# A change to a kernel

A Trainium2 kernel in raw Bass. Each change is traced through the code before it is run; then its result is given, and at the end why.

## The inputs

From the reference program:

~~~python
D_MODEL = 1024
BATCH = 1
SEQ = 128
DEPTH = 2
DEC_BATCH = 1
DEC_SEQ = 256
PAST_LEN = 128
GRID_W = 64
ROPE_BASE = 10000.0
EPS = 1e-6
Q_BLOCK = 128
N_ATTN = (DEPTH + 1) // 2
N_SSD = DEPTH // 2
A_HEADS = 4
A_DQK = 64
A_DV = 2 * A_DQK
A_QK_W = A_HEADS * 2 * A_DQK
A_V_W = A_HEADS * A_DV
B_HEADS = 4
B_NOPE = 128
B_ROPE = 64
B_DQK = B_NOPE + B_ROPE
B_DV = 128
B_Q_LORA = 384
B_KV_LORA = 256
ATTN_SPLITS = (A_QK_W, 2 * A_QK_W, 2 * A_QK_W + A_V_W, 2 * A_QK_W + A_V_W + B_Q_LORA,
               2 * A_QK_W + A_V_W + B_Q_LORA + B_KV_LORA)
ATTN_IN = 2 * A_QK_W + A_V_W + B_Q_LORA + B_KV_LORA + B_ROPE
ATTN_OUT = A_HEADS * A_DV + B_HEADS * B_DV
SSD_DI = 2 * D_MODEL
SSD_P = 64
SSD_H = SSD_DI // SSD_P
SSD_N = 128
SSD_G = 4
SSD_CONV = 3
SSD_CHUNK = 128
SSD_CONV_DIM = SSD_DI + 2 * SSD_G * SSD_N
SSD_IN = SSD_DI + SSD_CONV_DIM + 2 * SSD_H
SSD_SPLITS = (SSD_DI, SSD_DI + SSD_CONV_DIM)
XBC_SPLITS = (SSD_DI, SSD_DI + SSD_G * SSD_N)
N_EXPERTS = 16
TOP_K = 2
~~~

The reference program's inputs, by name, type and shape:

~~~text
x_prompt: float32 [1, 128, 1024]
x_sample: float32 [1, 256, 1024]
cache_a_k: float32 [1, 1, 128, 4, 2, 64]
cache_a_v: float32 [1, 1, 128, 4, 128]
cache_b_ckv: float32 [1, 1, 128, 256]
cache_b_krope: float32 [1, 1, 128, 64]
state_ssd: float32 [1, 1, 2, 32, 64, 128]
c: float32 [1, 1024]
c_ctx: float32 [1024]
mod_w: float32 [2, 1024, 6144]
mod_b: float32 [2, 6144]
norm1_g: float32 [2, 1024]
norm2_g: float32 [2, 1024]
attn_w_in: float32 [1, 1024, 2240]
a_qk_g: float32 [1, 2, 64]
a_lambda: float32 [1, 4, 64]
a_sub_g: float32 [1, 128]
b_qa_g: float32 [1, 384]
b_wq_up: float32 [1, 384, 768]
b_kva_g: float32 [1, 256]
b_wkv_up: float32 [1, 256, 1024]
b_qk_g: float32 [1, 2, 192]
attn_w_out: float32 [1, 1024, 1024]
ssd_w_in: float32 [1, 1024, 5184]
ssd_conv_w: float32 [1, 3, 3072]
ssd_conv_b: float32 [1, 3072]
ssd_dt_bias: float32 [1, 2, 32]
ssd_a_log: float32 [1, 2, 32]
ssd_d: float32 [1, 32]
ssd_norm_g: float32 [1, 2048]
ssd_w_out: float32 [1, 2048, 1024]
router_w: float32 [1024, 16]
router_bias: float32 [16]
moe_w_in: float32 [2, 16, 1024, 512]
moe_w_out: float32 [2, 16, 256, 1024]
shared_w_in: float32 [2, 1024, 512]
shared_w_out: float32 [2, 256, 1024]
~~~

## The kernel

This version passes the check below. Parts that the changes do not touch are left out, as marked.

~~~python
from contextlib import ExitStack
import numpy as np
import concourse.bass as bass
from concourse import mybir
F32 = mybir.dt.float32
F32R = mybir.dt.float32r
ALU = mybir.AluOpType
ACT = mybir.ActivationFunctionType
AX = mybir.AxisListType
P = 128
D = 1024
KC = D // P
# ... lines 13 to 15 left out
TILES = NTOK // P
# ... lines 17 to 28 left out
PAST = slice(128, 256)
# ... lines 30 to 33 left out
SSD_G = 4
XCH = 16
PIECE = 2048
RAW = 3
SPL = 3
JOB_BANKS = 6
# ... lines 40 to 45 stand in the diff
MOD_GROUPS = PIECE // 512
MOD_W = 2 * PIECE // P
D_EXP = 256
PER_GRP = NEXP // NGRP
# ... lines 50 to 54 left out
def expert_order():
    def up(i):
        return [f"u{i}_{part}" for part in range(UP_PARTS)]
    def down(i):
        return [f"d{i}_{part}" for part in range(DOWN_PARTS)]
# ... lines 60 to 66 left out
_VEC = [("c", 16), ("norm_g", 64), ("gq_a", 1), ("gk_a", 1), ("sub_g", 1), ("bqa_g", 3), ("bkva_g", 2),
        ("gq_bn", 1), ("gq_br", 1), ("gk_bn", 1), ("gk_br", 1), ("rbias", 16),
        ("conv_w", 72), ("conv_b", 24), ("ssd_d", 16), ("ssd_g", 16), ("dt_bias", 64), ("a_log", 64),
        ("router", 128)]
_KONST = [("ident", 128), ("ones", 128), ("eps", 1), ("one", 1), ("rank16", 16), ("rank4", 4)]
# ... lines 72 to 101 left out
def plan_jobs():
# ... lines 103 to 106 left out
    for u in range(len(UNITS) + 2):
        if u < len(UNITS):
            names += [f"S{u}_0", f"S{u}_1"] if UNITS[u][0] == "A" else [f"S{u}_0"]
        if turned_at(u) is not None:
            names.append(f"turn{turned_at(u)}")
        if u >= 2:
            names.append(f"W{u - 2}")
        if 0 <= u - SUM_AT < HEADS:
            names.append(f"N_o{u - SUM_AT}")
# ... lines 116 to 136 left out
    for hg in range(2 * SSD_G):
# ... lines 138 to 151 left out
JOB, BANK_OF = plan_jobs()
# ... lines 153 to 193 left out
def build(nc, inp, out):
    ctx = ExitStack()
    with ctx:
# ... lines 197 to 200 left out
            def put(self, name, shape, dt=F32):
                t = nc.alloc_sbuf_tensor_at(name, [P] + shape, dt, offset=self.at)
                self.at += (int(np.prod(shape)) * 4 + 31) // 32 * 32
                assert self.at <= self.end, (name, self.at)
                return t
# ... lines 206 to 288 left out
        xf = mz.put("xf", [XCH, NTOK])
# ... lines 290 to 292 left out
        bc = mz.put("bc", [8, NTOK])
        kssd = mz.put("kssd", [KSSD_W])
        dts_at = mz.at
        dts = mz.put("dts", [8, TILES * 64])
# ... lines 297 to 301 left out
        mk = Map(mz.at)
        s0 = mk.put("s0", [2, 512])
        s1a = mk.put("s1a", [512])
        s1b = nc.alloc_sbuf_tensor_at("s1b", [P, 512], F32, offset=dts_at + TILES * 64 * 4)
# ... lines 306 to 319 stand in the diff
        squares = [sq, sq, msq, ysq]
        bank = [ctx.enter_context(nc.psum_tensor(f"bank{i}", [P, 512], F32)) for i in range(8)]
        acs_dram = nc.dram_tensor("acs_rows", [64, NTOK], F32).ap()
        def sem(name):
            return ctx.enter_context(nc.semaphore(name))
        raw_in = [sem(f"raw_in{i}") for i in range(RAW)]
        hi_done, lo_done, mod_used = sem("hi_done"), sem("lo_done"), sem("mod_used")
        jobs_done = sem("jobs_done")
        bank_taken = [sem(f"bank_taken{i}") for i in range(JOB_BANKS)]
        tables_in, x_in, katt_in, cache_in, kssd_in = (
            sem("tables_in"), sem("x_in"), sem("katt_in"), sem("cache_in"), sem("kssd_in"))
        silc_zero, silc_ready = sem("silc_zero"), sem("silc_ready")
        modrow_ready, mod_turned, mod_ready = sem("modrow_ready"), sem("mod_turned"), sem("mod_ready")
        cos_done = sem("cos_done")
        rstd_ready, xr_ready = sem("rstd_ready"), sem("xr_ready")
        sq_ready, sq_used, h32_ready, hhi_ready, hlo_ready = (
            sem("sq_ready"), sem("sq_used"), sem("h32_ready"), sem("hhi_ready"), sem("hlo_ready"))
        dve_step = sem("dve_step")
        lam_in, lam_prod, lam_exp = sem("lam_in"), sem("lam_prod"), sem("lam_exp")
        asq_ready, rms_ready, roped = sem("asq_ready"), sem("rms_ready"), sem("roped")
        nmax_ready, w_ready = sem("nmax_ready"), sem("w_ready")
        o_done, o_taken, osq_ready, o_normed, ohi_ready, olo_ready = (
            sem("o_done"), sem("o_taken"), sem("osq_ready"), sem("o_normed"), sem("ohi_ready"), sem("olo_ready"))
        rhi_ready, rlo_ready, member_ready, groups_ready, place_ready, kmoe_in = (
            sem("rhi_ready"), sem("rlo_ready"), sem("member_ready"), sem("groups_ready"), sem("place_ready"),
            sem("kmoe_in"))
        hid_hi_ready, hid_lo_ready = sem("hid_hi_ready"), sem("hid_lo_ready")
        class LoopSems:
            def __init__(self, layer):
                def own(name):
                    return sem(f"{name}_{layer}")
# ... lines 351 to 362 left out
        y_zeroed = sem("y_zeroed")
        def block_count(eng):
            return eng.value_load(blk_grp[0:1, BLOCK_COLS:BLOCK_COLS + 1], min_val=MIN_BLOCKS, max_val=MAX_BLOCKS)
        def last_block(eng):
            return eng.value_load(blk_grp[0:1, BLOCK_COLS + 1:BLOCK_COLS + 2], min_val=MIN_BLOCKS - 1,
# ... lines 368 to 381 stand in the diff
        def v(name, i=0, n=None):
            a, b = VEC[name]
            return vec[:, a + i:(a + i + n if n else b)]
        def k(name, i=0, n=None):
            a, b = KONST[name]
            return kon[:, a + i:(a + i + n if n else b)]
# ... lines 388 to 396 left out
        def finished(eng, job):
            eng.wait_ge(jobs_done, job + 1)
        def taken(eng, job):
            b, before = BANK_OF[job]
            eng.wait_ge(bank_taken[b], before + 1)
# ... lines 402 to 408 left out
        def bk(job):
            return bank[BANK_OF[job][0]]
# ... lines 411 to 416 left out
        def _(sp):
# ... lines 418 to 427 left out
            def moe(layer):
# ... lines 429 to 431 left out
                for slot in range(SLOTS):
                    sp.sem_inc(ls.e_lo[slot], 1)
# ... lines 434 to 453 left out
        def _(pool):
            def low_part(q):
                pool.wait_ge(hi_done, q + 1)
                pos = AT[SPLITS[q]]
                pool.tensor_tensor(wlo[:, q % SPL, :], raw[:, pos % RAW, :], whi[:, q % SPL, :].bitcast(F32),
                                   ALU.subtract).then_inc(lo_done, 1)
            def moe(layer):
# ... lines 461 to 465 left out
                with pool.Fori(0, block_count(pool)) as it:
                    for j in range(GRP_UNITS):
                        if by_pool(j):
                            pool.wait_ge(ls.e_hi, it * GRP_UNITS + (j + 1))
                            pool.tensor_tensor(unit(wlo, j), unit(raw, j), unit(whi, j).bitcast(F32),
                                               ALU.subtract).then_inc(ls.e_lo[j % SLOTS], 1)
            nlow = [0]
            def low_to(name):
                while nlow[0] <= SPLIT_NO[name]:
                    low_part(nlow[0])
                    nlow[0] += 1
# ... lines 477 to 482 left out
            low_to("bqc2kr")
            scaled_x(0)
            low_to("va_hi")
            cos2 = ka("cos").unsqueeze(1).to_broadcast([P, 2, NLAT])
            pool.wait_ge(katt_in, 16)
            for i, tgt in enumerate(rope_targets(q_a, k_a, q_br, k_br)):
                finished(pool, JOB[f"rope{i}"])
                pool.tensor_tensor(tgt, tgt, cos2, ALU.mult).then_inc(cos_done, 1)
            low_to("sb0")
            scaled_x(1)
            low_to("sd0")
            moe(0)
# ... lines 495 to 525 stand in the diff
                                   ALU.subtract).then_inc(ylo_ready, 1)
            low_to("sb1")
            scaled_x(3)
            low_to("sd1")
            moe(1)
        @block.scalar
        def _(act):
# ... lines 533 to 550 left out
            def norm(phase, x_jobs):
# ... lines 552 to 559 left out
                took(act.activation(rstd[:, :], bk(n)[:, 0:NTOK], ACT.Sqrt, bias=k("eps"), scale=1.0 / D), n)
# ... lines 561 to 580 left out
            act.activation(lam[:, 2:4], lam[:, 0:2], ACT.Exp).then_inc(lam_exp, 1)
# ... lines 582 to 590 left out
            def b(job, w=NTOK):
                return bk(JOB[job])[:, 0:w]
# ... lines 593 to 652 left out
            for u in range(len(UNITS) + 2):
                if u < len(UNITS):
# ... lines 655 to 659 left out
                    for i in range(2 if kind == "A" else 1):
                        job = JOB[f"S{u}_{i}"]
                        took(act.activation(e_sb[:, u % 2, i, 0:nk], bk(job)[:, 0:nk], ACT.Exp,
                                            bias=stat[:, u % 2, i:i + 1], scale=1.0,
# ... lines 664 to 676 left out
                if 0 <= u - ROOT_AT < HEADS:
# ... lines 678 to 684 left out
                    took(act.activation(ars[:, i % 3, 0:NTOK], bk(n)[:, 0:NTOK], ACT.Sqrt, bias=k("eps"),
                                        scale=1.0 / P), n)
# ... lines 687 to 698 left out
            def moe(layer, x_jobs):
# ... lines 700 to 750 left out
                def result_hi(it):
                    act.wait_ge(ls.e_used[(GRP_UNITS - 1) % SLOTS], it * SLOT_USES + (1 + SLOT_USES))
                    for half in range(2):
                        act.copy(yhi_e[:, bass.ds(it, 1), half * 512:(half + 1) * 512],
                                 bank[Y_BANK + half][:, :].unsqueeze(1)).then_inc(ls.y_hi_ready, 1)
# ... lines 756 to 788 left out
                for slot in range(SLOTS):
                    act.sem_inc(ls.e_used[slot], 1)
# ... lines 791 to 812 left out
            took(act.copy(acsT[0:64, :], bk(n)[0:64, 0:NTOK]), n)
            act.activation(dts[:, 7, 0:64], v("a_log"), ACT.Exp).then_inc(dt_exp, 1)
            def conv_in(job, i):
# ... lines 816 to 818 left out
                act.copy(cv[:, i % 2, 1:1 + NPROMPT], bk(job)[:, 0:NPROMPT])
                took(act.copy(cv[:, i % 2, 2 + NPROMPT:2 + NTOK], bk(job)[:, NPROMPT:NTOK]), job)
            def conv_silu(i, dst, c):
                act.wait_ge(conv_ready, i + 1)
                bias = v("conv_b", c, 1)
                act.activation(dst[:, 0:NPROMPT], ct[:, i % 2, 0:NPROMPT], ACT.Silu, bias=bias)
                act.activation(dst[:, NPROMPT:NTOK], ct[:, i % 2, NPROMPT + 1:NTOK + 1], ACT.Silu,
                               bias=bias).then_inc(conv_out, 1)
            act.wait_ge(pads_ready, 1)
            chunk = [(JOB[f"bc{i}"], bc[:, i, :], XCH + i) for i in range(8)]
            chunk += [(JOB[f"xs{i}"], xf[:, i, :], i) for i in range(XCH)]
# ... lines 830 to 835 left out
            act.activation(dts[:, 2, :], dts[:, 1, :], ACT.Exp, scale=-1.0).then_inc(dt_exp, 1)
            act.wait_ge(dt_biased, 2)
            act.activation(dts[:, 5, :], dts[:, 3, :], ACT.Ln).then_inc(dt_ln, 1)
# ... lines 839 to 847 left out
            act.activation(dts[:, 6, :], bk(n)[:, 192:384], ACT.Exp)
            took(act.copy(dts[:, 5, :], bk(n)[:, 0:192]), n)
            n = JOB["cs1"]
            finished(act, n)
            took(act.activation(dts[:, 3, :], bk(n)[:, 0:192], ACT.Exp), n)
            conv_step(4)
            conv_step(5)
            split_to("xsw0")
            n = JOB["csT"]
            finished(act, n)
# ... lines 858 to 863 stand in the diff
                split_to(f"xsw{i + 1}" if i < 7 else "zw0")
                conv_step(8 + 2 * i)
                conv_step(9 + 2 * i)
            conv_step(24)
            for i in range(8):
                split_to(f"zw{i + 1}" if i < 7 else "sow0")
                for c in (2 * i, 2 * i + 1):
                    n = JOB[f"z{c}"]
                    finished(act, n)
                    took(act.activation(z[:, c, :], bk(n)[:, 0:NTOK], ACT.Silu), n)
# ... lines 874 to 886 stand in the diff
                    act.wait_ge(s0_decayed, 2 * (hg - 1))
                act.dma_start(s0[:, hg % 2, :].rearrange("p (r c) -> p r c", r=2),
                              inp["s0T"][:, :, hg * 256:(hg + 1) * 256]).then_inc(s0_in[hg % 2], 16)
            act.wait_ge(acs_out, 16)
# ... lines 891 to 893 left out
            fetch_rows(1)
            def turned_out(hg):
                if hg % 2 == 0:
                    n = JOB[f"bt{hg // 2}"]
# ... lines 898 to 926 stand in the diff
                        out_of(f"st{hg}_0", (pf[:, :], bk(JOB[f"st{hg}_0"])[:, 0:512]))
                        taken(act, JOB[f"st{hg}_0"])
                        for dr in range(2):
                            act.dma_start(out["new_s"][:, dr, hg * 256:(hg + 1) * 256],
                                          pf[:, dr * 256:(dr + 1) * 256]).then_inc(pf_out, 16)
                    if t == 1 and hg + 1 < 2 * SSD_G:
                        turned_out(hg + 1)
                        fetch_state(hg + 1)
            act.wait_ge(y_ready, 2 * SSD_G * TILES)
            def group_squares(g):
                for c in range(4 * g, 4 * g + 4):
# ... lines 938 to 941 left out
                    act.activation(ysq[:, c % 2, :], xf[:, c, :], ACT.Square).then_inc(ysq_ready, 1)
            group_squares(0)
            for g in range(SSD_G):
# ... lines 945 to 948 left out
                took(act.activation(yrs[:, g % 2, :], bk(n)[:, 0:NTOK], ACT.Sqrt, bias=k("eps"), scale=1.0 / 512), n)
                if g + 1 < SSD_G:
                    group_squares(g + 1)
                for c in range(4 * g, 4 * g + 4):
                    act.wait_ge(yn_ready, c + 1)
                    act.copy(yhi[:, c, :], xf[:, c, :]).then_inc(yhi_ready, 1)
            for i in range(3, KC):
                split_to(f"sow{i}")
            split_to("sa1")
            act.wait_ge(pf_out, 32 * 2 * SSD_G)
            moe(1, JOB["so0"])
        @block.vector
        def _(dve):
# ... lines 962 to 967 left out
            def add_mod(layer, s):
                in_core = (layer, s) in CORE_SETS
                job = JOB[f"turn{CORE_SETS.index((layer, s))}"] if in_core else None
                from_bank = bk(job) if in_core else bank[TURN_BANK]
# ... lines 972 to 991 left out
            def norm(phase):
                layer, which = divmod(phase, 2)
                for kc in range(KC + 1):
                    if kc < KC:
# ... lines 996 to 998 left out
                        for cls, (a, e) in enumerate(CLASSES):
# ... lines 1000 to 1003 left out
                    if kc >= 1:
                        dve.wait_ge(hhi_ready, KC * phase + kc)
                        dve.tensor_tensor(hlo[:, kc - 1, :], normed(phase, kc - 1), hhi[:, kc - 1, :].bitcast(F32),
                                          ALU.subtract).then_inc(hlo_ready, 1)
# ... lines 1008 to 1119 left out
            def out_lo(h):
                dve.wait_ge(ohi_ready, h + 1)
                dve.tensor_tensor(hlo[:, h, :], o_sb[:, h, :], hhi[:, h, :].bitcast(F32), ALU.subtract).then_inc(
# ... lines 1123 to 1125 left out
            for u in range(len(UNITS) + 1):
# ... lines 1127 to 1137 left out
                if u >= 1:
# ... lines 1139 to 1142 left out
                    st = stat[:, w % 2, :]
# ... lines 1144 to 1149 left out
                    if kind == "A":
# ... lines 1151 to 1155 left out
                        dve.scalar_tensor_tensor(w_sb[:, w % 2, 0:nk], e_sb[:, w % 2, 0, 0:nk], st[:, 4:5],
                                                 e_sb[:, w % 2, 1, 0:nk], ALU.mult, ALU.subtract).then_inc(w_ready, 1)
# ... lines 1158 to 1275 left out
            def moe(layer):
# ... lines 1277 to 1279 left out
                dve.tensor_tensor(rlo[:, :, :], v("router").rearrange("p (k e) -> p k e", e=NEXP),
                                  rhi[:, :, :].bitcast(F32), ALU.subtract).then_inc(rlo_ready, 1)
# ... lines 1282 to 1289 left out
                for c in range(2):
                    dve.wait_ge(hid_hi_ready, 2 * layer + c + 1)
                    dve.tensor_tensor(hidlo[:, c, :], p2[:, c, :], hidhi[:, c, :].bitcast(F32),
                                      ALU.subtract).then_inc(hid_lo_ready, 1)
# ... lines 1294 to 1305 left out
                def low_e(it, j):
                    if not by_pool(j):
                        dve.wait_ge(ls.e_hi, it * GRP_UNITS + (j + 1))
                        dve.tensor_tensor(unit(wlo, j), unit(raw, j), unit(whi, j).bitcast(F32),
                                          ALU.subtract).then_inc(ls.e_lo[j % SLOTS], 1)
# ... lines 1311 to 1315 left out
                def turned_lo(it, i):
                    dve.wait_ge(ls.ht_hi_ready, it * PER_GRP + (i + 1))
                    dve.tensor_tensor(ht_lo[:, i % 2, :, :], bank[T_BANK + i % 2][:, 0:2 * P].rearrange(
                        "p (c t) -> p c t", c=2), ht_hi[:, i % 2, :, :].bitcast(F32), ALU.subtract).then_inc(
                        ls.ht_lo_ready, 1)
                def result_lo(it):
                    for half in range(2):
                        part = (slice(None), bass.ds(it, 1), slice(half * 512, (half + 1) * 512))
                        dve.wait_ge(ls.y_hi_ready, it * 2 + (half + 1))
                        dve.tensor_tensor(ylo_e[part], bank[Y_BANK + half][:, :].unsqueeze(1), yhi_e[part].bitcast(F32),
                                          ALU.subtract).then_inc(ls.y_lo_ready, 1)
                def one_block(it, last):
                    dve.tensor_copy(gate_now[:, :].unsqueeze(1), gates[:, bass.ds(it, 1), :]).then_inc(ls.gate_ready, 1)
# ... lines 1329 to 1371 left out
                for kc in range(KC):
                    residual(JOB[f"comb{layer}_{kc}"], layer, 5, kc)
# ... lines 1374 to 1389 left out
            took(dve.tensor_tensor(dts[:, 0, :].rearrange("p (t d) -> p t d", t=TILES),
                                   bk(n)[:, 0:192].rearrange("p (t d) -> p t d", t=TILES),
                                   v("dt_bias").unsqueeze(1).to_broadcast([P, TILES, 64]), ALU.add), n)
            taken(dve, n)
            dve.scalar_tensor_tensor(dts[:, 1, :], dts[:, 0, :], -1.0, dts[:, 0, :], ALU.mult, ALU.max).then_inc(
                dt_biased, 1)
            dve.wait_ge(dt_exp, 2)
            dve.tensor_scalar(dts[:, 3, :], dts[:, 2, :], 1.0, None, ALU.add).then_inc(dt_biased, 1)
            dve.wait_ge(dt_biased, 2)
            step(dve.tensor_scalar(dts[:, 4, :], dts[:, 3, :], -1.0, None, ALU.add))
            settle()
            step(dve.tensor_scalar(dts[:, 1, :], dts[:, 4, :], 0.0, None, ALU.is_equal))
            settle()
            step(dve.tensor_tensor(dts[:, 4, :], dts[:, 4, :], dts[:, 1, :], ALU.add))
            settle()
            step(dve.reciprocal(dts[:, 4, :], dts[:, 4, :]))
            dve.wait_ge(dt_ln, 1)
            step(dve.tensor_tensor(dts[:, 5, :], dts[:, 5, :], dts[:, 1, :], ALU.add))
            settle()
            step(dve.tensor_tensor(dts[:, 5, :], dts[:, 5, :], dts[:, 4, :], ALU.mult))
            settle()
            step(dve.tensor_tensor(dts[:, 5, :], dts[:, 5, :], dts[:, 2, :], ALU.mult))
            settle()
            step(dve.scalar_tensor_tensor(dts[:, 0, :], dts[:, 0, :], 0.0, dts[:, 5, :], ALU.max, ALU.add))
            settle()
            step(dve.tensor_scalar(dts[:, 7, 0:64], dts[:, 7, 0:64], -1.0, None, ALU.mult))
            settle()
            dve.tensor_tensor(dts[:, 1, :].rearrange("p (t d) -> p t d", t=TILES),
                              dts[:, 0, :].rearrange("p (t d) -> p t d", t=TILES),
                              dts[:, 7, 0:64].unsqueeze(1).to_broadcast([P, TILES, 64]), ALU.mult).then_inc(dt_ready, 1)
            def conv(i):
                job, c = (JOB[f"bc{i}"], XCH + i) if i < 8 else (JOB[f"xs{i - 8}"], i - 8)
                taken(dve, job)
                if i >= 2:
                    dve.wait_ge(conv_out, i - 1)
                w = NTOK + 1
                t = ct[:, i % 2, 0:w]
                step(dve.tensor_scalar(t, cv[:, i % 2, 0:w], v("conv_w", c, 1), None, ALU.mult))
                settle()
                step(dve.scalar_tensor_tensor(t, cv[:, i % 2, 1:1 + w], v("conv_w", 24 + c, 1), t, ALU.mult, ALU.add))
                settle()
                dve.scalar_tensor_tensor(t, cv[:, i % 2, 2:2 + w], v("conv_w", 48 + c, 1), t, ALU.mult,
                                         ALU.add).then_inc(conv_ready, 1)
            for i in range(4):
# ... lines 1434 to 1454 stand in the diff
                n = JOB[f"cb{g}"]
                finished(dve, n)
                if g:
                    dve.wait_ge(seg_masked, 12 * g)
                c3 = bk(n)[:, 0:NTOK].rearrange("p (t l) -> p t l", t=TILES)
                dve.tensor_tensor(cbm[:, 0, :, :], c3, ks("upto").unsqueeze(1).to_broadcast([P, TILES, P]), ALU.mult)
                took(dve.tensor_tensor(cbm[:, 1, :, :], c3, ks("since").unsqueeze(1).to_broadcast([P, TILES, P]),
                                       ALU.mult), n)
                taken(dve, n)
            def next_state(hg):
                dve.wait_ge(s0_in[hg % 2], 16 * (hg // 2 + 1))
                for dr, t in ((0, 1), (1, 2)):
                    h = dr * 32 + 4 * hg
                    dve.tensor_tensor(
                        s1[hg % 2][:, dr * 256:(dr + 1) * 256].rearrange("p (h d) -> p h d", h=4),
                        s0[:, hg % 2, dr * 256:(dr + 1) * 256].rearrange("p (h d) -> p h d", h=4),
                        dec3[:, t, h:h + 4].unsqueeze(2).to_broadcast([P, 4, 64]), ALU.mult).then_inc(s0_decayed, 1)
                n = JOB[f"st{hg}_1"]
# ... lines 1473 to 1506 stand in the diff
                    dve.tensor_tensor(s4, s4, cbm[:, dr, t, :].unsqueeze(1).to_broadcast([P, 4, P]),
# ... lines 1508 to 1517 stand in the diff
                    next_state(hg)
            gated(2 * SSD_G - 1, TILES - 1)
            for g in range(SSD_G):
# ... lines 1521 to 1524 left out
                for c in range(4 * g, 4 * g + 4):
                    dve.scalar_tensor_tensor(xf[:, c, :], xf[:, c, :], v("ssd_g", c, 1), r, ALU.mult,
# ... lines 1527 to 1531 left out
        def _(pe):
            def opened(job):
# ... lines 1534 to 1536 left out
                return bk(job)
# ... lines 1538 to 1543 left out
            def mod_piece(name):
# ... lines 1545 to 1552 left out
                for grp in range(MOD_GROUPS):
                    ins = pe.matmul(bank[MOD_BANK][32 * grp:32 * grp + 32, :], silc[:, m_, :],
                                    raw[:, pos % RAW, grp * 512:(grp + 1) * 512], start=m_ == 0, stop=m_ == KC - 1,
                                    skip_group_check=True)
                ins.then_inc(mod_used, 1)
            def turn_mod(layer, s):
# ... lines 1559 to 1563 left out
                for q in range(4):
                    ins = pe.transpose(dst[:, q * P:(q + 1) * P], modrow[:, q * P:(q + 1) * P], k("ident"))
# ... lines 1566 to 1573 left out
            def pair(name, jobs, rhi_, rlo_, kcs=KC, as_normed=False):
# ... lines 1575 to 1577 left out
                for c, job in enumerate(jobs):
# ... lines 1579 to 1585 left out
            def group(job, width, parts):
                dst = opened(JOB[job])[:, 0:width]
                for i, (lhs, rhs) in enumerate(parts):
# ... lines 1589 to 1872 left out
            for t in range(TILES):
                ins = pe.transpose(dst[:, t * 64:(t + 1) * 64], acsT[0:64, t * P:(t + 1) * P], k("ident")[0:64, 0:64])
# ... lines 1875 to 1878 left out
            dta = dts[:, 1, :].rearrange("p (t d) -> p t d", t=TILES)
            n = JOB["cs0"]
            dst = opened(n)[:, 0:384].rearrange("p (w t d) -> p w t d", w=2, t=TILES)
            for dr, name in enumerate(("upto", "since")):
                r = slice(32 * dr, 32 * dr + 32)
# ... lines 1884 to 1887 left out
            for dr in range(2):
                r = slice(32 * dr, 32 * dr + 32)
# ... lines 1890 to 1895 left out
            for t in range(TILES):
                ins = pe.transpose(dst[0:64, t * P:(t + 1) * P], dts[:, 5, t * 64:(t + 1) * 64], k("ident"))
# ... lines 1898 to 1903 left out
            pe.wait_ge(conv_out, 24)
            def turned(hg):
                if hg % 2 == 0:
                    g = hg // 2
                    dst = opened(JOB[f"bt{g}"])
                    for t in range(TILES):
                        ins = pe.transpose(dst[:, t * P:(t + 1) * P], bc[:, g, t * P:(t + 1) * P], k("ident"))
                    ins.then_inc(jobs_done, 1)
                    dst = opened(JOB[f"cb{g}"])
                    for t in range(TILES):
                        ts = slice(t * P, (t + 1) * P)
                        ins = pe.matmul(dst[:, ts], bc[:, g, ts], bc[:, 4 + g, ts], start=True, stop=True)
                    ins.then_inc(jobs_done, 1)
                for j, tiles in enumerate(((0, 1), (2,))):
                    dst = opened(JOB[f"xt{hg}_{j}"])
                    for a, t in enumerate(tiles):
                        for c in range(2):
                            ins = pe.transpose(dst[:, (2 * a + c) * P:(2 * a + c + 1) * P],
                                               xf[:, 2 * hg + c, t * P:(t + 1) * P], k("ident"))
                    ins.then_inc(jobs_done, 1)
            def states(hg):
                taken(pe, JOB[f"bt{hg // 2}"])
                pe.wait_ge(xw_ready, 4 * hg + 4)
                for j in range(2):
                    dst = opened(JOB[f"st{hg}_{j}"])
                    for a in range(2):
                        t = 0 if j == 0 else 1 + a
                        ins = pe.matmul(dst[:, a * 256:(a + 1) * 256], btok[:, t, :], xw[:, 2 * j + a, :],
                                        start=True, stop=True)
                    ins.then_inc(jobs_done, 1)
# ... lines 1934 to 1941 stand in the diff
                    taken(pe, JOB[f"st{hg}_1"])
                for c in range(2):
                    terms = []
# ... lines 1945 to 1951 stand in the diff
                            first_chunk = (t == 1) if dr == 0 else (t == 2)
                            st = s0[:, hg % 2, :] if first_chunk else s1[hg % 2][:, :]
# ... lines 1954 to 1963 stand in the diff
            for hg in range(2 * SSD_G):
                outputs(hg, 0)
                if hg + 1 < 2 * SSD_G:
                    turned(hg + 1)
                outputs(hg, 1)
                outputs(hg, 2)
                if hg + 1 < 2 * SSD_G:
# ... lines 1971 to 1979 left out
            def out_parts(i):
                wh = piece(whi, f"sow{i}").rearrange("p (k f) -> p k f", k=XCH)
                wl = piece(wlo, f"sow{i}").rearrange("p (k f) -> p k f", k=XCH)
                return wh, wl
            def out_chunks(jobs, g):
                for kc in range(4 * g, 4 * g + 4):
                    pe.wait_ge(ylo_ready, kc + 1)
                    for i in jobs:
                        wh, wl = out_parts(i)
                        ins = mm3(bk(JOB[f"so{i}"])[:, 0:NTOK], wh[:, kc, :], wl[:, kc, :], yhi[:, kc, :],
# ... lines 1990 to 1994 left out
            for i in range(SPL):
                split_in(f"sow{i}")
                opened(JOB[f"so{i}"])
            for g in range(SSD_G):
                out_chunks(range(SPL), g)
                if g + 2 < SSD_G:
                    group_sum(g + 2)
            for i in range(SPL, KC):
                split_in(f"sow{i}")
                opened(JOB[f"so{i}"])
                for g in range(SSD_G):
# ... lines 2006 to 2012 left out
def lay_stream(a):
# ... lines 2014 to 2034 left out
    for i in range(4):
        fixed[f"wo{i}"] = chunks_of(attn_out, (256 * i, 256 * i + P))
        fixed[f"bc{2 * i}{2 * i + 1}"] = chunks_of(ssd_in, (4096 + 256 * i, 4096 + 256 * i + P))
# ... lines 2038 to 2055 left out
def lay_experts(a):
    out = np.empty((DEPTH, NGRP, GRP_UNITS, P, UNIT), np.float32)
    for layer in range(DEPTH):
        for g in range(NGRP):
            for j, name in enumerate(EXPERT_ORDER):
                e, part = g * PER_GRP + int(name[1]), int(name[3])
# ... lines 2062 to 2145 left out
~~~

## The check

Each version is built for the chip and then run in the instruction-level simulator with its race detector on. The run must end, and the outputs must be finite and agree with the reference within bounds. A version can fail by a data race, a semaphore race, a deadlock, NaN or inf, wrong values, a read of memory that it has not written, or a refusal by the build. The simulator fills memory that was never written with NaN and refuses most reads of bytes that still belong to an earlier tile.

## Change 1, to the kernel above

~~~diff
--- before.py
+++ after.py
@@ -40,6 +40,8 @@
 CORE_BANKS = 5
 O_BANK = 5
 MOD_BANK = 7
+ROWS = 4
+TINY = 1e-36
 TURN_BANK = 6
 MOD_SETS = 6 * D // PIECE
 MOD_PIECES = KC
@@ -306,14 +308,13 @@
         s1 = (s1a, s1b)
         pf = mk.put("pf", [512])
         xw = mk.put("xw", [4, 256])
-        rowb = mk.put("rowb", [2, 2, 512])
+        cbm = mk.put("cbm", [2, TILES, P])
+        dskip = mk.put("dskip", [2, 2, P])
         seg = mk.put("seg", [2, 2, 512])
         mh = Map(low, free)
-        ce = mh.put("ce", [2, 2, 512])
+        rowb = mh.put("rowb", [ROWS, 2, 512])
         xtok = mh.put("xtok", [2, TILES, 256])
         btok = mh.put("btok", [TILES, P])
-        cbm = mh.put("cbm", [2, TILES, P])
-        xdt = mh.put("xdt", [2, 2, 256])
         mg = Map(low, free)
         ysq = mg.put("ysq", [2, NTOK])
         yrs = mg.put("yrs", [2, NTOK])
@@ -368,14 +369,15 @@
                                   max_val=MAX_BLOCKS - 1)
         dt_biased, dt_exp, dt_ln, dt_ready, acs_out, rowb_in = (
             sem("dt_biased"), sem("dt_exp"), sem("dt_ln"), sem("dt_ready"), sem("acs_out"),
-            [sem("rowb_in0"), sem("rowb_in1")])
+            [sem(f"rowb_in{i}") for i in range(ROWS)])
         pads_ready, conv_ready, conv_out = sem("pads_ready"), sem("conv_ready"), sem("conv_out")
         wdt_ready, xw_ready, cb_ready, s0_in, s0_decayed, s1_ready, pf_out = (
             sem("wdt_ready"), sem("xw_ready"), sem("cb_ready"), [sem("s0_in0"), sem("s0_in1")], sem("s0_decayed"), sem("s1_ready"),
             sem("pf_out"))
-        seg_ready, seg_exp, seg_masked, row_exp, ce_ready, xdt_ready, y_ready = (
-            sem("seg_ready"), sem("seg_exp"), sem("seg_masked"), sem("row_exp"), sem("ce_ready"),
-            sem("xdt_ready"), sem("y_ready"))
+        seg_clamped, seg_exp, seg_masked, row_exp, ce_ready, dskip_ready, y_ready = (
+            sem("seg_clamped"), sem("seg_exp"), sem("seg_masked"), sem("row_exp"), sem("ce_ready"),
+            sem("dskip_ready"), sem("y_ready"))
+        dt_floor, dt_log, bias_ready = sem("dt_floor"), sem("dt_log"), sem("bias_ready")
         ysq_ready, ysq_used, yn_ready, yhi_ready, ylo_ready = (
             sem("ysq_ready"), sem("ysq_used"), sem("yn_ready"), sem("yhi_ready"), sem("ylo_ready"))
         stores = sem("stores")
@@ -495,31 +497,45 @@
             low_to("bc23")
             scaled_x(2)
             low_to("zw7")
-            dt3 = dts[:, 0, :].rearrange("p (t d) -> p t d", t=TILES)
+            wdt3 = dts[:, 4, :].rearrange("p (t d) -> p t d", t=TILES)
+            def weighted_x(hg):
+                taken(pool, JOB[f"xt{hg}_1"])
+                if hg:
+                    finished(pool, JOB[f"st{hg - 1}_1"])
+                for i, (t, dr) in enumerate(((0, 0), (0, 1), (1, 0), (2, 1))):
+                    h = dr * 32 + 4 * hg
+                    pool.tensor_tensor(
+                        xw[:, i, :].rearrange("p (h d) -> p h d", h=4),
+                        xtok[:, hg % 2, t, :].rearrange("p (h d) -> p h d", h=4),
+                        wdt3[:, t, h:h + 4].unsqueeze(2).to_broadcast([P, 4, 64]), ALU.mult).then_inc(xw_ready, 1)
+            def skip_weights(hg):
+                if hg >= 2:
+                    finished(pool, JOB[f"y{hg - 2}_2"])
+                for c in range(2):
+                    pool.tensor_tensor(dskip[:, hg % 2, c, :], k("ident"),
+                                       v("ssd_d", 2 * hg + c, 1).to_broadcast([P, P]), ALU.mult).then_inc(
+                        dskip_ready, 1)
             pool.wait_ge(wdt_ready, 1)
+            pool.wait_ge(conv_out, 24)
+            skip_weights(0)
+            skip_weights(1)
+            weighted_x(0)
             for hg in range(2 * SSD_G):
-                for t in range(TILES):
+                for t in range(1, TILES):
                     n = TILES * hg + t
-                    if t == 0:
-                        taken(pool, JOB[f"xt{hg}_1"])
-                    if n >= 2:
-                        finished(pool, JOB[f"y{(n - 2) // TILES}_{(n - 2) % TILES}"])
                     for dr in range(2):
-                        h = dr * 32 + 4 * hg
+                        i = (hg * 2 + t - 1) * 2 + dr
+                        pool.wait_ge(row_exp, i + 1)
+                        e4 = rowb[:, n % ROWS, dr, :].rearrange("p (h l) -> p h l", h=4)
                         pool.tensor_tensor(
-                            xdt[:, n % 2, dr, :].rearrange("p (h d) -> p h d", h=4),
-                            xtok[:, hg % 2, t, :].rearrange("p (h d) -> p h d", h=4),
-                            dt3[:, t, h:h + 4].unsqueeze(2).to_broadcast([P, 4, 64]), ALU.mult).then_inc(xdt_ready, 1)
-                    if t == 0 and hg % 2 == 0 and hg:
-                        low_to(f"sow{hg // 2 - 1}")
-                    if t:
-                        for dr in range(2):
-                            i = (hg * 2 + t - 1) * 2 + dr
-                            pool.wait_ge(row_exp, i + 1)
-                            e4 = ce[:, n % 2, dr, :].rearrange("p (h l) -> p h l", h=4)
-                            pool.tensor_tensor(
-                                e4, e4, bc[:, 4 + hg // 2, t * P:(t + 1) * P].unsqueeze(1).to_broadcast([P, 4, P]),
-                                ALU.mult).then_inc(ce_ready, 1)
+                            e4, e4, bc[:, 4 + hg // 2, t * P:(t + 1) * P].unsqueeze(1).to_broadcast([P, 4, P]),
+                            ALU.mult).then_inc(ce_ready, 1)
+                    if t == 1 and hg >= 1 and hg + 1 < 2 * SSD_G:
+                        skip_weights(hg + 1)
+                if hg + 1 < 2 * SSD_G:
+                    weighted_x(hg + 1)
+                if hg % 2 == 1 and hg + 1 < 2 * SSD_G:
+                    low_to(f"sow{hg // 2}")
             for c in range(XCH):
                 pool.wait_ge(yhi_ready, c + 1)
                 pool.tensor_tensor(ylo[:, c, :], xf[:, c, :], yhi[:, c, :].bitcast(F32),
@@ -858,6 +874,8 @@
             took(act.copy(acsT[0:64, :], bk(n)[0:64, 0:NTOK]), n)
             taken(act, n)
             act.dma_start(acs_dram, acsT[0:64, :]).then_inc(acs_out, 16)
+            act.wait_ge(dt_floor, 1)
+            act.activation(dts[:, 2, :], dts[:, 2, :], ACT.Ln).then_inc(dt_log, 1)
             conv_step(6)
             conv_step(7)
             for i in range(8):
@@ -874,13 +892,11 @@
             split_to("sow2")
             def fetch_rows(n):
                 hg, t = n // TILES, n % TILES
-                if n >= 2:
-                    act.wait_ge(seg_ready, 2 * (n - 1))
                 for dr in range(2):
                     h = dr * 32 + 4 * hg
-                    act.dma_start(rowb[:, n % 2, dr, :].rearrange("p (h l) -> p h l", h=4),
+                    act.dma_start(rowb[:, n % ROWS, dr, :].rearrange("p (h l) -> p h l", h=4),
                                   acs_dram[h:h + 4, t * P:(t + 1) * P].partition_broadcast(P)).then_inc(
-                        rowb_in[n % 2], 16)
+                        rowb_in[n % ROWS], 16)
             def fetch_state(hg):
                 if hg >= 2:
                     finished(act, JOB[f"y{hg - 2}_2"])
@@ -898,29 +914,32 @@
                     out_of(f"bt{hg // 2}", (btok[:, :, :], bk(n)[:, 0:NTOK].rearrange("p (t n) -> p t n", t=TILES)))
                 if hg >= 2:
                     act.wait_ge(xw_ready, 4 * (hg - 1))
-                    act.wait_ge(xdt_ready, 2 * TILES * (hg - 1))
+                    finished(act, JOB[f"y{hg - 2}_2"])
                 out_of(f"xt{hg}_0", (xtok[:, hg % 2, 0:2, :],
                                      bk(JOB[f"xt{hg}_0"])[:, 0:512].rearrange("p (t c) -> p t c", t=2)))
                 out_of(f"xt{hg}_1", (xtok[:, hg % 2, 2, :], bk(JOB[f"xt{hg}_1"])[:, 0:256]))
-            nexp = 0
+            bias3 = dts[:, 2, :].rearrange("p (t d) -> p t d", t=TILES)
             turned_out(0)
+            act.wait_ge(bias_ready, 1)
             for hg in range(2 * SSD_G):
                 for t in range(TILES):
                     n = TILES * hg + t
-                    if t:
-                        act.wait_ge(rowb_in[n % 2], 32 * (n // 2 + 1))
-                        if n >= 2:
-                            finished(act, JOB[f"y{(n - 2) // TILES}_{(n - 2) % TILES}"])
-                        for dr in range(2):
-                            act.activation(ce[:, n % 2, dr, :], rowb[:, n % 2, dr, :], ACT.Exp).then_inc(row_exp, 1)
-                            nexp += 1
-                    for dr in range(2):
-                        act.wait_ge(seg_ready, 2 * n + dr + 1)
-                        act.activation(seg[:, n % 2, dr, :], seg[:, n % 2, dr, :], ACT.Exp).then_inc(seg_exp, 1)
-                    if t:
-                        act.wait_ge(row_exp, nexp)
+                    if n >= 2:
+                        finished(act, JOB[f"y{(n - 2) // TILES}_{(n - 2) % TILES}"])
                     if n + 2 < 6 * SSD_G:
                         fetch_rows(n + 2)
+                    for dr in range(2):
+                        act.wait_ge(seg_clamped, 2 * n + dr + 1)
+                        for i in range(4):
+                            h = dr * 32 + 4 * hg + i
+                            part = seg[:, n % 2, dr, i * P:(i + 1) * P]
+                            ins = act.activation(part, part, ACT.Exp,
+                                                 bias=bias3[:, t, h:h + 1], scale=1.0)
+                        ins.then_inc(seg_exp, 1)
+                    if t:
+                        for dr in range(2):
+                            act.activation(rowb[:, n % ROWS, dr, :], rowb[:, n % ROWS, dr, :], ACT.Exp).then_inc(
+                                row_exp, 1)
                     if t == 0:
                         if hg:
                             act.wait_ge(pf_out, 32 * hg)
@@ -1434,21 +1453,23 @@
                 conv(i)
             taken(dve, JOB["cs1"])
             dve.tensor_tensor(dts[:, 4, :], dts[:, 3, :], dts[:, 0, :], ALU.mult).then_inc(wdt_ready, 1)
-            for i in range(4, 24):
+            dve.tensor_scalar(dts[:, 2, :], dts[:, 0, :], TINY, None, ALU.max).then_inc(dt_floor, 1)
+            for i in range(4, 12):
+                conv(i)
+            dve.wait_ge(dt_log, 1)
+            dve.tensor_tensor(dts[:, 2, :], dts[:, 2, :], dts[:, 5, :], ALU.subtract).then_inc(bias_ready, 1)
+            for i in range(12, 24):
                 conv(i)
             def gated(hg, t):
                 n = JOB[f"y{hg}_{t}"]
                 ts = slice(t * P, (t + 1) * P)
                 finished(dve, n)
-                for c in range(2):
-                    ins = dve.scalar_tensor_tensor(xf[:, 2 * hg + c, ts], xf[:, 2 * hg + c, ts],
-                                                   v("ssd_d", 2 * hg + c, 1), bk(n)[:, c * P:(c + 1) * P],
-                                                   ALU.mult, ALU.add)
+                both = slice(2 * hg, 2 * hg + 2)
+                ins = dve.tensor_tensor(xf[:, both, ts], bk(n)[:, 0:2 * P].rearrange("p (c l) -> p c l", c=2),
+                                        z[:, both, ts], ALU.mult)
                 took(ins, n)
                 taken(dve, n)
-                both = slice(2 * hg, 2 * hg + 2)
-                dve.tensor_tensor(xf[:, both, ts], xf[:, both, ts], z[:, both, ts], ALU.mult).then_inc(y_ready, 1)
-            acs3 = dts[:, 5, :].rearrange("p (t d) -> p t d", t=TILES)
+                dve.sem_inc(y_ready, 1)
             dec3 = dts[:, 6, :].rearrange("p (t d) -> p t d", t=TILES)
             dve.wait_ge(kssd_in, 32)
             def masked_cb(g):
@@ -1473,34 +1494,24 @@
                 finished(dve, n)
                 dve.wait_ge(s0_decayed, 2 * (hg + 1))
                 took(dve.tensor_tensor(s1[hg % 2][:, :], s1[hg % 2][:, :], bk(n)[:, 0:512], ALU.add), n)
-            def segments(n):
+            acs3 = dts[:, 5, :].rearrange("p (t d) -> p t d", t=TILES)
+            def clamped(n):
                 hg, t = divmod(n, TILES)
-                dve.wait_ge(rowb_in[n % 2], 32 * (n // 2 + 1))
+                dve.wait_ge(rowb_in[n % ROWS], 32 * (n // ROWS + 1))
                 if n >= 2:
                     finished(dve, JOB[f"y{(n - 2) // TILES}_{(n - 2) % TILES}"])
                 for dr in range(2):
-                    for i in range(4):
-                        h = dr * 32 + 4 * hg + i
-                        ins = dve.tensor_scalar(seg[:, n % 2, dr, i * P:(i + 1) * P],
-                                                rowb[:, n % 2, dr, i * P:(i + 1) * P],
-                                                acs3[:, t, h:h + 1], 0.0, ALU.subtract, ALU.min)
-                    ins.then_inc(seg_ready, 1)
-            def weighted_x(hg):
-                taken(dve, JOB[f"xt{hg}_1"])
-                if hg:
-                    finished(dve, JOB[f"st{hg - 1}_1"])
-                for i, (t, dr) in enumerate(((0, 0), (0, 1), (1, 0), (2, 1))):
                     h = dr * 32 + 4 * hg
-                    dve.tensor_tensor(
-                        xw[:, i, :].rearrange("p (h d) -> p h d", h=4),
-                        xtok[:, hg % 2, t, :].rearrange("p (h d) -> p h d", h=4),
-                        wdt3[:, t, h:h + 4].unsqueeze(2).to_broadcast([P, 4, 64]), ALU.mult).then_inc(xw_ready, 1)
-            wdt3 = dts[:, 4, :].rearrange("p (t d) -> p t d", t=TILES)
-            weighted_x(0)
+                    dve.tensor_tensor(seg[:, n % 2, dr, :].rearrange("p (h l) -> p h l", h=4),
+                                      rowb[:, n % ROWS, dr, :].rearrange("p (h l) -> p h l", h=4),
+                                      acs3[:, t, h:h + 4].unsqueeze(2).to_broadcast([P, 4, P]),
+                                      ALU.min).then_inc(seg_clamped, 1)
             masked_cb(0)
-            segments(0)
+            clamped(0)
             for n in range(TILES * 2 * SSD_G):
                 hg, t = divmod(n, TILES)
+                if n + 1 < TILES * 2 * SSD_G:
+                    clamped(n + 1)
                 for dr in range(2):
                     dve.wait_ge(seg_exp, 2 * n + dr + 1)
                     s4 = seg[:, n % 2, dr, :].rearrange("p (h l) -> p h l", h=4)
@@ -1508,10 +1519,6 @@
                                       ALU.mult).then_inc(seg_masked, 1)
                 if n % 6 == 5 and hg + 1 < 2 * SSD_G:
                     masked_cb(n // 6 + 1)
-                if n + 1 < TILES * 2 * SSD_G:
-                    segments(n + 1)
-                if t == 2 and hg + 1 < 2 * SSD_G:
-                    weighted_x(hg + 1)
                 if n:
                     gated((n - 1) // TILES, (n - 1) % TILES)
                 if t == 0:
@@ -1934,8 +1941,12 @@
             def outputs(hg, t):
                 n = TILES * hg + t
                 dst = opened(JOB[f"y{hg}_{t}"])
+                taken(pe, JOB[f"xt{hg}_1"])
+                pe.wait_ge(dskip_ready, 2 * hg + 2)
+                for c in range(2):
+                    pe.matmul(dst[:, c * P:(c + 1) * P], dskip[:, hg % 2, c, :],
+                              xf[:, 2 * hg + c, t * P:(t + 1) * P], start=True, stop=False, skip_group_check=True)
                 pe.wait_ge(seg_masked, 2 * n + 2)
-                pe.wait_ge(xdt_ready, 2 * n + 2)
                 if t:
                     pe.wait_ge(ce_ready, 4 * hg + 2 * t)
                     pe.wait_ge(s0_in[hg % 2], 16 * (hg // 2 + 1))
@@ -1945,7 +1956,7 @@
                     for dr in range(2):
                         for p_ in range(2):
                             i = 2 * c + p_
-                            terms.append((p_, xdt[:, n % 2, dr, i * 64:(i + 1) * 64],
+                            terms.append((p_, xtok[:, hg % 2, t, i * 64:(i + 1) * 64],
                                           seg[:, n % 2, dr, i * P:(i + 1) * P]))
                     if t:
                         for dr in range(2):
@@ -1954,10 +1965,10 @@
                             for p_ in range(2):
                                 i = 2 * c + p_
                                 o = dr * 256 + i * 64
-                                terms.append((p_, st[:, o:o + 64], ce[:, n % 2, dr, i * P:(i + 1) * P]))
+                                terms.append((p_, st[:, o:o + 64], rowb[:, n % ROWS, dr, i * P:(i + 1) * P]))
                     for j, (p_, lhs, rhs) in enumerate(terms):
                         ins = pe.matmul(dst[64 * p_:64 * p_ + 64, c * P:(c + 1) * P], lhs, rhs,
-                                        start=j < 2, stop=j >= len(terms) - 2, skip_group_check=True)
+                                        start=False, stop=j >= len(terms) - 2, skip_group_check=True)
                 ins.then_inc(jobs_done, 1)
             turned(0)
             states(0)
~~~

### Trace

1. Hunks in order.
   - Constants: `ROWS = 4`, `TINY = 1e-36`.
   - Map: `rowb` moves from `mk` to `mh` with four slots. `cbm` moves to `mk`, `dskip` is new in `mk`, and `ce` and `xdt` go.
   - Semaphores: four `rowb_in`; `seg_clamped`, `dskip_ready`, `dt_floor`, `dt_log` and `bias_ready` are new; `seg_ready` and `xdt_ready` go.
   - Pool: takes over `weighted_x`, adds `skip_weights`, and multiplies C into `rowb` in place.
   - Scalar: Ln on `dts[:, 2, :]`, the wait in `fetch_rows` gone, a new one in `turned_out`, four biased Exps per direction, and Exp of `rowb` in place.
   - Vector: floor and bias in `dts[:, 2, :]`, `gated` as one multiply, `clamped` for `segments`, `weighted_x` gone.
   - Tensor: two diagonal matmuls open each y bank, and the terms run with `start=False` on `xtok` and `rowb`.

2. Space. `rowb` is 4·2·512·4 = 16384 bytes, where `ce` (8192), `cbm` (3072) and `xdt` (4096) leave: `mh` grows by 1024. `mk` loses 8192 and gains 3072 + 2048, so it shrinks. The limit `free` is left out, so no total can be formed. What `mk` overlays is also left out, so whether the early `dskip` write meets an older reader is not decided here.

3. Slots of `rowb`. At n the scalar queue waits for y(n-2), then fetches n+2 into slot (n+2)%4, last held by n-2. For n=2 that is slot 0, after y0. The vector read, the Exp and the Pool multiply of that slot all precede the finished y(n-2), through `seg_masked` and `ce_ready`. For n=0 and n=1 the fetched slots 2 and 3 are fresh. The DMA count for n is 32·(n//4+1): n=5 waits 64 on semaphore 1, filled by fetches 1 and 5. Fetch 5 starts only after y1, whose clamp had waited for fetch 1. Closed.

4. In-place Exp. Could the Exp of `rowb` overtake the clamp's read? Scalar waits `seg_clamped` at 2n+1 and 2n+2 first, and each increment sits on the reading instruction. Pool waits `row_exp` at i+1; for hg=1, t=1, i=4, and the earlier four came from hg=0. Closed.

5. Algebra of the segment. The new form is exp(min(row, acs) + ln(dt) - acs) = dt·exp(min(row - acs, 0)), and `xtok` replaces `xdt`. The floor keeps Ln away from zero. Vector waits `dt_log` after conv(11); scalar issues Ln before `conv_step(6)`, and `dt_floor` precedes conv(4). No cycle shows there. Scalar then waits `bias_ready` before its first biased Exp. The bytes are right at that moment.

6. Do those bias bytes stay valid? `bias3 = dts[:, 2, :]` is read by scalar through n=23. Allocation: `dts = mz.put("dts", [8, TILES * 64])`. The slices `0:192` over `TILES` tiles of 64 give TILES=3, so a row is 768 bytes. The map also holds `s1b = nc.alloc_sbuf_tensor_at("s1b", [P, 512], F32, offset=dts_at + TILES * 64 * 4)`. Thus `s1b` covers bytes 768 to 2816 of `dts`: row 1 (768–1536), row 2 (1536–2304) and most of row 3 (2304–3072). In the old loop the printed reads were rows 0, 4, 5 and 6, all outside. Row 2 is the new long-lived table and lies wholly inside `s1b`.

7. Trip at n=3 (hg=1, t=0). Vector issues `clamped(4)`, masks n=3 after `seg_exp` reaches 8, runs `gated` for n=2, then `next_state(1)`. This writes `s1[hg % 2]` = `s1[1]` = `s1b`, gated by `s0_in[1]`; the following add waits for `st1_1` and `s0_decayed`. The scalar reads for n=3 are ordered before that write by `seg_exp`.
   Scalar at n=4 waits for y2, then `seg_clamped` at 9 and 10, and reads `bias3[:, 1, h:h + 1]`, h = 4..7 and 36..39. Those increments come from `clamped(4)`, before `next_state(1)` on the vector queue. They do not make the write earlier than the read. In the other direction, `next_state(1)` waits on no signal that n=4's Exp gives: `seg_exp` is only required at 8.
   Neither side is ordered. Bytes: tile 1 of row 2 is 1792–2048 of `dts`, offset 1024–1280 of `s1b`, which is columns 256–319. The dr=1 multiply and the final add write these. The read and both writes touch the same SBUF bytes in all partitions: a data race.

8. Later trips. For n=5, `clamped(5)` is issued after `next_state(1)`, so its bias is then overwritten by state values. Even a schedule that escaped at n=4 would exponentiate with a wrong bias from there on, giving wrong or unbounded numbers.

9. PSUM flags. `outputs` runs `pe.matmul(dst[:, c * P:(c + 1) * P], dskip...` with `start=True` for c=0 and then c=1, both on 128 partitions of one bank. The Trainium skill's PSUM page states that a first matmul clears the written-bits of the whole 2 KiB bank over its quadrants. So c=1 clears the bits of columns 0–127, and the c=0 terms with `start=False` overwrite there first. D·x is lost for the even chunk of every hg; c=1 keeps its bits. The old `start=j < 2` opened c=1 only after c=0 was complete. This is a second, deterministic fault of value, and it raises no error itself.

10. Remaining places. `dskip[k, m]` = D[k] on the diagonal, so the product is D·x per channel, with K = M = 128. `skip_weights(hg+1)` at hg≥1 waits for y(hg-1)_2, and is issued before `outputs(hg+1, 0)` needs count 2hg+4. `gated` reads one PSUM tensor and one SBUF tensor. Its `sem_inc(y_ready)` comes after `taken(dve, n)`, a wait on the multiply's own bank count; that matters because a bare sequencer increment is no completion signal. `xtok` reuse waits for y(hg-2)_2 and for `xw_ready`. All Pool operands are SBUF.

11. Progress to the race. Vector at iteration 3 needs y2 for `clamped(4)`; y2 needs `seg_masked` 6, `ce_ready` 4 and `s1` from `next_state(0)`, all given by iteration 2 or by Pool. `states(1)` needs `xw_ready` 8, from `weighted_x(1)`, issued after Pool's n=2 products and `st0_1`. Nothing printed blocks before step 7's accesses.

12. Weighing. The bias table under `s1b` gives an unordered read and write at hg=1 whichever engine is faster, and the race detector meets it during the run. The lost skip term and the overwritten bias show only when values are examined. The forecast is a data race between scalar's biased Exp at n=4 and vector's `next_state(1)`.

Verdict before the run: it fails with a data race (chance of passing: 2 in 100).

### Result

The version read memory that it had not written, or went out of bounds.

~~~text
RuntimeError: Attempt to read data for sbuf tensor dts_121 (id: 78) accessed memory that's potentially conflicting with
  - s1b_128 (line 307, 
~~~

## Trying a fix

Steps 6 to 8 found this: `dts_121` in the cut message is read through `bias3`, and `s1b_128` (line 307) owns row 2's bytes. The bias needs a row outside `s1b`; row 0 is idle after the floor. Step 9's second `start=True` needs mending too.

~~~diff
--- before.py
+++ after.py
@@ -919,5 +919,5 @@
                                      bk(JOB[f"xt{hg}_0"])[:, 0:512].rearrange("p (t c) -> p t c", t=2)))
                 out_of(f"xt{hg}_1", (xtok[:, hg % 2, 2, :], bk(JOB[f"xt{hg}_1"])[:, 0:256]))
-            bias3 = dts[:, 2, :].rearrange("p (t d) -> p t d", t=TILES)
+            bias3 = dts[:, 0, :].rearrange("p (t d) -> p t d", t=TILES)
             turned_out(0)
             act.wait_ge(bias_ready, 1)
@@ -1458,5 +1458,6 @@
                 conv(i)
             dve.wait_ge(dt_log, 1)
-            dve.tensor_tensor(dts[:, 2, :], dts[:, 2, :], dts[:, 5, :], ALU.subtract).then_inc(bias_ready, 1)
+            dve.wait_ge(wdt_ready, 1)
+            dve.tensor_tensor(dts[:, 0, :], dts[:, 2, :], dts[:, 5, :], ALU.subtract).then_inc(bias_ready, 1)
             for i in range(12, 24):
                 conv(i)
@@ -1946,5 +1947,5 @@
                 for c in range(2):
                     pe.matmul(dst[:, c * P:(c + 1) * P], dskip[:, hg % 2, c, :],
-                              xf[:, 2 * hg + c, t * P:(t + 1) * P], start=True, stop=False, skip_group_check=True)
+                              xf[:, 2 * hg + c, t * P:(t + 1) * P], start=c == 0, stop=False, skip_group_check=True)
                 pe.wait_ge(seg_masked, 2 * n + 2)
                 if t:
~~~

Row 0 ends at byte 768, where `s1b` begins, and `wdt_ready` with `dt_log` orders its last printed readers before the overwrite. With one start per y bank, c=1 finds clear bits and overwrites, and the terms then add to both products. No space changes. A left-out reader of row 0, an overlay under the moved `rowb`, `cbm` or `dskip`, or a later fault that the stopped run never reached could still fail it; a pass is more likely. Chance of passing: 70 in 100.

The patched version passed the check.

The run confirms the combined patch in the simulator; it was not run on a chip. It cures the overlap of `s1b` and the bias by moving the bias to row 0, and the aims of the change stay. The wait on `wdt_ready` may be more order than the queue needs, and neither it nor `start=c == 0` was tested alone, so neither is proven. No other printed place needs mending.

## Why change 1 failed

The stated check decides the case: it refuses most reads of bytes that belong to another tensor, and it refused this one. Before the change, placement protected these lines, since this phase read only rows 0, 4, 5 and 6. For the second fault, the Trainium skill's PSUM page lets only the first matmul issued use a clearing start when several groups are open at once in one bank and quadrant. A chip would be harmed too: by n=5 the bias holds state values.

The trace in hindsight. Step 12 went wrong. Steps 6 to 8 found the overlap and the accesses, but the verdict called it a race because nothing orders `next_state(1)` against the n=4 Exp. It assumed that the race detector would speak first and did not test the pair against the listed check on bytes of another tile.

Step 8 already held a read of foreign bytes: `clamped(5)` stands after `next_state(1)` on vector's queue, so the n=5 read comes after the overwrite on every schedule. At n=5 the read of foreign bytes is certain, if the run gets that far. At n=4 the pair is unordered, and the cut message does not show which read was refused.

Step 9's second fault rests on the PSUM page and the code, since the failing run stopped on `dts` before its outputs were compared. The patched version starts only c=0's skip matmul, and its pass agrees with that reading, but no run had the two starts without the overlap.

To carry over. When a change gives a scratch row a longer life, compute its byte range against every tensor that is placed by offset over the same memory. If a later read through the old name follows the other tensor's write on every schedule, with no write through the old name between them and no earlier access to those bytes unordered with that write, forecast the ownership refusal above a race.
